# A change to a kernel

A Trainium2 kernel in raw Bass. Each change is traced through the code before it is run; then its result is given, and at the end why.

## The inputs

From the reference program:

~~~python
D_MODEL = 1024
BATCH = 1
SEQ = 256
DEPTH = 2
N_A_LAYERS = DEPTH // 2
N_B_LAYERS = DEPTH - N_A_LAYERS
D_FF = 2816
A_HEADS = 8
A_KEY_DIM = 128
A_VAL_DIM = D_MODEL // A_HEADS
A_FORGET_DIM = A_HEADS * A_KEY_DIM
A_VAL_WIDTH = A_HEADS * A_VAL_DIM
A_IN_WIDTH = 2 * A_FORGET_DIM + 2 * A_VAL_WIDTH
A_CHUNK = 64
B_WINDOWS = (128, 512, 2048)
B_DILATIONS = (1, 4, 16)
B_GROUPS = 3
B_HEADS = 16
B_HEAD_DIM = D_MODEL // B_HEADS
B_QKV_WIDTH = B_GROUPS * B_HEADS * B_HEAD_DIM
B_BLOCK = 128
NUM_BUCKETS = 32
MAX_DISTANCE = 2048
EPS = 1e-6
N_A_LAYERS_2 = DEPTH // 2
N_B_LAYERS_2 = DEPTH - N_A_LAYERS_2
HEAD_DIM = 64
SB_HEADS = D_MODEL // HEAD_DIM
SWA_Q_HEADS = D_MODEL // HEAD_DIM
SWA_KV_HEADS = 4
SWA_GROUP = SWA_Q_HEADS // SWA_KV_HEADS
WINDOW = 128
Q_BLOCK = 128
ROPE_THETA = 10000.0
RMS_EPS = 1e-6
FFN_RES_SCALE = 0.5
_drawn_inputs = setup_inputs
def setup_inputs(seed=0):
    out = dict(first_inputs(seed))
    for name, value in second_inputs(seed + 1).items():
        if name != "x":
            out[name + "_2"] = value
    return out
def setup_inputs(seed=0):
    import zlib
    import numpy as np
    out = dict(_drawn_inputs(seed))
    spreads = {}
    factors = {'k_gain': 3.381,
     'b_q_gain': 3.607,
     'ffn1_norm_2': 6.31,
     'mix_norm_2': 4.928,
     'ffn2_norm_2': 7.312,
     'kv_norm_2': 8.0,
     'swa_sinks_2': 166.074,
     'final_norm_2': 23.987}
    for name, (base, spread) in spreads.items():
        noise = np.random.default_rng([zlib.crc32(name.encode()), seed]).standard_normal(out[name].shape)
        drawn = base * np.exp(spread * noise) if base else spread * noise
        out[name] = __import__('jax').numpy.asarray(drawn.astype(out[name].dtype))
    for name, factor in factors.items():
        out[name] = (out[name] * factor).astype(out[name].dtype)
    return out
~~~

## The kernel

This version passes the check below. Parts that the changes do not touch are left out, as marked.

~~~python
import math
from contextlib import ExitStack
import numpy as np
import concourse.bass as bass
from concourse import mybir
ALU = mybir.AluOpType
ACT = mybir.ActivationFunctionType
AX = mybir.AxisListType
F32 = mybir.dt.float32
F32R = mybir.dt.float32r
I32 = mybir.dt.int32
P = 128
T = 256
D = 1024
KC = D // P
FF = 2816
FC = FF // P
FPAIRS = FC // 2
W2 = 2 * P
NPAIR = KC // 2
# ... lines 21 to 25 left out
HEADS = 16
HD = 64
GROUPS = 3
WINDOWS = (128, 512, 2048)
DILATIONS = (1, 4, 16)
# ... lines 31 to 37 stand in the diff
KV_HEADS = 4
# ... lines 39 to 46 left out
def t5_bucket(dist):
    exact = BUCKETS // 2
    large = exact + (np.log(np.maximum(dist, 1) / exact) / np.log(MAX_DISTANCE / exact) * (BUCKETS - exact)).astype(np.int32)
# ... lines 50 to 56 stand in the diff
for _name, _width in CONST_WIDTHS:
# ... lines 58 to 60 left out
def constants():
# ... lines 62 to 78 left out
    for half in range(2):
# ... lines 80 to 89 left out
    half = HD // 2
    inv_freq = np.float32(ROPE_THETA) ** (-np.arange(half, dtype=np.float32) / np.float32(half))
# ... lines 92 to 104 stand in the diff
    ctx = ExitStack()
    def sb(name, shape, dt=F32, stack=ctx):
        return stack.enter_context(nc.sbuf_tensor(name, shape, dt))
    def sem(name):
        return ctx.enter_context(nc.semaphore(name))
# ... lines 110 to 114 left out
    def stage(name, kind, count, per_fill=1):
# ... lines 116 to 136 left out
    rows = 0
# ... lines 138 to 143 left out
    updates = [
        ("input", [("g", NG(0, 0))]),
        ("down0", [("g", NG(0, 1))]),
        ("hgrn_out", [("g", NG(0, 2))]),
        ("down1", [("g", NG(1, 0)), ("k", GAIN["kv_norm"])]),
        ("down2", [("g", NG(1, 1))]),
# ... lines 150 to 158 left out
    updates = [(n, us) for n, us in updates if n == "input" or n in stages]
# ... lines 160 to 172 left out
    shift = sb("shift", [P, 8])
# ... lines 174 to 187 stand in the diff
    spare.close()
# ... lines 189 to 196 left out
    gains = sb("gains", [P, GAIN_ROWS])
# ... lines 198 to 210 left out
    r_col = sb("r_col", [P, P])
    r_diag = sb("r_diag", [P, P])
# ... lines 213 to 221 left out
    flat = lambda t: t.rearrange("p c t -> p (c t)")
    ident, ones = const("ident"), const("ones")
    region = ExitStack()
# ... lines 225 to 236 left out
    swa_mask = sb("swa_mask", [P, T], F32, region)
    region.close()
    init = ExitStack()
    x_in = sb("x_in", [P, T // P, D], F32, init)
# ... lines 241 to 247 stand in the diff
    OUT_TURNED = (0, 1, 2, 7)
    BANK_LAST = 3
# ... lines 250 to 258 left out
    evac_done = sem("evac_done")
# ... lines 260 to 271 left out
    bias_in, bias_masked, bias_made, bias_copied, bias_stored = [sem(n) for n in ("bias_in", "bias_masked", "bias_made", "bias_copied", "bias_stored")]
# ... lines 273 to 298 left out
    o_ready = sem("o_ready")
# ... lines 300 to 315 left out
    def bank_of(fill):
# ... lines 317 to 322 stand in the diff
        return hT[:, bass.ds(2 * i, 2), part, :]
    def wide(bank, part):
# ... lines 325 to 327 left out
    operand = {"g": (xg_hi, xg_lo), "k": (xk_hi, xk_lo)}
# ... lines 329 to 331 left out
    before = dict(zip(order[1:], order))
    slot0 = lambda n: (n, n // 2, n % 2, kinds[n])
    FIRST_ROWS = GAIN["kv_norm"]
    LATE_LOADS = len(GAIN) - 1 + 5
    region = ExitStack()
# ... lines 337 to 367 left out
    HG_SLOTS = HG_QFI + HG_UNITS
    HG_TICKS = HG_SLOTS + NPAIR
    HG_SCORES = 3
    HG_OUT = 2
# ... lines 372 to 378 stand in the diff
    HG_PAIRED = 6
# ... lines 380 to 401 left out
        return ap.rearrange("p (n b) -> p n b", b=2 * b)[:, :, b * second:b * second + b]
# ... lines 403 to 416 stand in the diff
    dl_rcp = sb("dl_rcp", [P, 2, 2], F32, region)
    dl_oT = [sb(f"dl_oT{n}", [P, KC, T], F32R, region) for n in range(2)]
# ... lines 419 to 425 left out
    dl_bias_in0, dl_bias_in1 = [sem(n) for n in ("dl_bias_in0", "dl_bias_in1")]
    dl_scored, dl_biased, dl_neg, dl_exp, dl_rd, dl_sc0, dl_sc1 = [
        sem(n) for n in ("dl_scored", "dl_biased", "dl_neg", "dl_exp", "dl_rd", "dl_sc0", "dl_sc1")]
    dl_turned, dl_PTd, dl_pv, dl_ohi = [sem(n) for n in ("dl_turned", "dl_PTd", "dl_pv", "dl_ohi")]
    DL_UNIT = 3 * GROUPS
    DL_UNITS = HEADS // 4
    DL_SLOTS = DL_UNIT * DL_UNITS
# ... lines 433 to 441 stand in the diff
    def dl_projected(point):
        if point == 2 * DL_SLOTS - 1:
# ... lines 444 to 447 left out
    def dl_slot(t):
        return t // DL_UNIT, t % DL_UNIT, t % DL_UNIT >= 2 * GROUPS
# ... lines 450 to 467 stand in the diff
    sk_v = sb("sk_v", [P, 2, T // P, 4 * HD], F32, region)
# ... lines 469 to 487 left out
    SK_BANK, SK_OUT = 2, 6
# ... lines 489 to 505 left out
    region = ExitStack()
# ... lines 507 to 513 left out
        sb(n, [P, 2, 2, 4], F32, region) for n in ("sw_max", "sw_nmax", "sw_sum", "sw_sink", "sw_den", "sw_rcp")]
# ... lines 515 to 524 left out
        c, odd = divmod(a, 2)
        return ps[:, SW_BANK + odd, T * c:T * (c + 1)] if tile else ps[:, SW_BANK + 2, P * a:P * (a + 1)]
    def sw_biased(u, a, tile):
        S = sw_S[:, u % 2, :]
# ... lines 529 to 536 left out
    block = ctx.enter_context(nc.Block())
# ... lines 538 to 560 left out
        def twos(name, col, skip=0, count=None):
# ... lines 562 to 612 left out
    def _(pe):
        pe.sem_inc(slot_done, 2)
        pe.sem_inc(first_half_done, 2)
        def products(n, n2, par, kind, hi, lo, fill, bank, wait_x=None, mid=None):
# ... lines 617 to 636 left out
        def value_products(n, n2, par, kind, hi, lo, fill, bank, mid=None):
# ... lines 638 to 655 left out
        def wide_products(n, n2, par, kind, moving, fill, bank, waits, first=True, last=True, chunk0=0, mid=None):
# ... lines 657 to 730 left out
        def hgrn():
# ... lines 732 to 735 left out
            def late(t):
# ... lines 737 to 756 left out
                for hd in hg_heads(t, 3):
# ... lines 758 to 763 left out
                    for half in range(2):
# ... lines 765 to 778 left out
                        E = hg_E[:, hd % HG_DEEP, LEVELS - 2, P * half:P * (half + 1)]
# ... lines 780 to 783 left out
            for t in range(HG_TICKS):
# ... lines 785 to 804 left out
                if t in HG_BIAS_AT:
                    g = HG_BIAS_AT.index(t)
                    if g:
# ... lines 808 to 815 stand in the diff
                slot = dl_projected(point)
                if slot is not None and not dl_slot(slot)[2]:
# ... lines 818 to 825 left out
                for two in dl_due(point, DL_PV):
                    u, c = divmod(two, 2)
                    pe.wait_ge(dl_PTd, 2 * two + 2)
# ... lines 829 to 875 stand in the diff
                    n = st["base"] + t
                    u, j, values = dl_slot(t)
                    hi, lo = operand["k" if values or j % 2 else "g"]
# ... lines 879 to 1076 left out
    def _(act):
        own = CONST_AT["blk64"][0]
        act.dma_start(cst[:, 0:own], io["consts"][:, 0:own]).then_inc(const_in, 16)
        rows = lambda name, n: bass.AP(io[name].tensor, 0, [[P, n], [1, P]])
        act.dma_start(rows_in[0:FIRST_ROWS, :], rows("norm_gain", FIRST_ROWS)).then_inc(rows_arrived, 16)
        nc.scalar.preload_act_table_set("natural_log_exp_and_others")
        def split_high(n, n2, par, kind, halves=(0, 1)):
# ... lines 1084 to 1086 left out
            for half in halves:
# ... lines 1088 to 1090 left out
                nc.scalar.activation(whi[:, par, off:off + size], raw[:, 2 * par + half, :size], ACT.Copy).then_inc(hi_done, 1)
        def high_x(e, m, fill):
# ... lines 1093 to 1099 stand in the diff
                act.wait_ge(ss_ready, e)
            nc.scalar.activation(squares_of[m][:, :], xpair(m), ACT.Square).then_inc(sq_done if m else acc_done, 1)
            for c in range(2 * m, 2 * m + 2) if e == LAST else ():
                col = GAIN["final_norm_2"] + c
                nc.scalar.activation(fin[:, c, :], x[:, c, :], ACT.Copy, scale=gains[:, col:col + 1]).then_inc(final_y, 1)
        def norm(e, cols=T):
# ... lines 1106 to 1151 left out
        def hgrn():
# ... lines 1153 to 1172 left out
            def late(t):
# ... lines 1174 to 1180 left out
                for u in hg_split(t):
                    act.wait_ge(hg_og, u + 1)
                    nc.scalar.activation(hg_oT[0][:, 2 * u:2 * u + 2, :], hg_out[:, 2 * u:2 * u + 2, :], ACT.Copy).then_inc(hg_ohi, 1)
                for hd in hg_heads(t, 4):
                    act.wait_ge(hg_o, hd + 1)
                    if hd:
# ... lines 1187 to 1207 stand in the diff
                    if t % 3 == 2 and t - 1 < HG_PAIRED:
# ... lines 1209 to 1258 left out
                    if t % 3 == 0:
# ... lines 1260 to 1275 stand in the diff
                    n = dl_qk_number(slot)
                    act.wait_ge(dl_ss, n + 1)
                    if n:
                        act.wait_ge(dl_qkd, n)
                    nc.scalar.activation(dl_rr[:, :], ps[:, BANK_SUM, :], ACT.Ln, scale=1.0 / HD, bias=eps[:, :]).then_inc(dl_ln, 1)
                    act.wait_ge(dl_ln, n + 1)
                    nc.scalar.activation(dl_rr[:, :], dl_rr[:, :], ACT.Exp, scale=-0.5).then_inc(dl_rrd, 1)
                for two in dl_due(point, DL_PV):
# ... lines 1284 to 1300 stand in the diff
                        load_bias(hd + 2)
# ... lines 1302 to 1312 left out
            for t in range(DL_TICKS):
                steps(2 * t)
                if t < DL_SLOTS:
                    n = st["base"] + t
                    split_high(n + 2, (n + 2) // 2, n % 2, kinds[n + 2], (0,))
                    if t == 0:
                        stage_norm("dil")
                        nc.scalar.activation(dl_blk[:, :], const("blk64"), ACT.Copy).then_inc(dl_blkr, 1)
                    turn_first = dl_slot(t)[1] > 2 * GROUPS
                    if not dl_slot(t)[2]:
                        squared(t)
                    if turn_first:
                        steps(2 * t + 1)
                    split_high(n + 2, (n + 2) // 2, n % 2, kinds[n + 2], (1,))
                    if not turn_first:
                        steps(2 * t + 1)
                else:
                    out_slot("dil_out", t - DL_SLOTS)
                    steps(2 * t + 1)
        def stick():
# ... lines 1333 to 1363 left out
                        for tile, name in ((sk_mask, "neg_mask"), (sk_ident, "ident"), (sk_suffix, "neg_suffix"), (sk_ones, "neg_ones")):
# ... lines 1365 to 1417 left out
        for half in range(2):
# ... lines 1419 to 1457 left out
    def _(dve):
        dve.sem_inc(lo_done, 4)
        dve.sem_inc(evac_done, 2)
        def split_low(n, n2, par, kind, halves=(0, 1)):
# ... lines 1462 to 1474 left out
        def low_x(e, m):
            uses = updates[e][1]
            for n, (which, col) in enumerate(uses):
                ready = xg_ready if which == "g" else xk_ready
# ... lines 1479 to 1486 stand in the diff
            if between:
# ... lines 1488 to 1500 left out
        def scaled(out, fill, e, factor=None):
            if factor is None:
                op = nc.vector.tensor_tensor(pair(out), pair(bank_of(fill)), r_of(e), ALU.mult)
# ... lines 1504 to 1515 stand in the diff
            for tt in range(T // P):
                op = nc.vector.tensor_scalar(out[:, tt, :], bank_of(fill)[:, W2 * tt:W2 * (tt + 1)], r_col[:, tt:tt + 1], None, ALU.mult)
            op.then_inc(evac_done, 1)
        def ffn(f):
            st, e = stages[f"up{f}"], reads[f"up{f}"]
            def body(i):
                p = FPAIRS * f + i
                first = isinstance(i, int) and i == 0
# ... lines 1524 to 1566 left out
        def hgrn():
# ... lines 1568 to 1601 left out
            def late(t):
                if t != HG_GATE[-1]:
                    split_outputs(t)
                for hd in hg_heads(t, 5):
                    dve.wait_ge(hg_or, hd + 1)
                    nc.vector.scalar_tensor_tensor(hg_out[:, hd, :], hg_out[:, hd, :], aux[:, HG_NORM:HG_NORM + 1], hg_rms[:, :],
                                                   ALU.mult, ALU.mult).then_inc(hg_on, 1)
                if t == HG_GATE[-1]:
                    split_outputs(t)
# ... lines 1611 to 1617 stand in the diff
                if t < HG_SLOTS:
# ... lines 1619 to 1688 left out
        def dil():
            st, e, ek = stages["dil"], reads["dil"], reads["dil"] - 1
            def steps(point):
                slot = dl_projected(point)
                if slot is not None and not dl_slot(slot)[2]:
                    n, (u, j, _) = dl_qk_number(slot), dl_slot(slot)
                    g = j // 2
                    dve.wait_ge(dl_rrd, n + 1)
                    if j % 2 == 0:
                        if u:
                            dve.wait_ge(dl_scored, 4 * u)
                        op = nc.vector.scalar_tensor_tensor(dl_q[:, g, :], dl_t[:, slot % 2, :], q_gain[:, g:g + 1],
                                                            dl_rr[:, :], ALU.mult, ALU.mult)
                    else:
                        if u > 1:
                            dve.wait_ge(dl_scored, 4 * (u - 1))
                        op = nc.vector.scalar_tensor_tensor(dl_k[:, u % 2, g, :], dl_t[:, slot % 2, :], aux[:, HG_NORM + 1 + g:HG_NORM + 2 + g],
                                                            dl_rr[:, :], ALU.mult, ALU.mult)
                    op.then_inc(dl_qkd, 1)
                for two in dl_due(point, DL_PV):
# ... lines 1709 to 1737 stand in the diff
# ... lines 1738 to 1740 left out
# ... lines 1741 to 1754 stand in the diff
# ... lines 1755 to 1757 left out
                        nc.vector.tensor_tensor(dl_sq_lo[:, :], dl_sq[:, :], dl_sq_hi[:, :].bitcast(F32), ALU.subtract).then_inc(dl_sqlo, 1)
                    split_low(n + 2, (n + 2) // 2, n % 2, kinds[n + 2], (1,))
                else:
                    out_slot("dil_out", t - DL_SLOTS)
                if t >= DL_SLOTS or dl_slot(t)[1] != 2 * GROUPS:
                    steps(2 * t + 1)
        def stick():
            st, e = stages["stick"], reads["stick"]
            def late(t):
                for u in sk_scores_at(t):
                    for odd in range(2):
                        own = slice(3 * T * odd, 3 * T * (odd + 1))
# ... lines 1770 to 1912 left out
        norm(LAST, cols=T // P, bank=BANK_LAST)
        dve.wait_ge(final_turned, 1)
        for half in range(2):
# ... lines 1916 to 1918 left out
    def _(pool):
# ... lines 1920 to 1942 left out
        def hgrn():
# ... lines 1944 to 1947 left out
            for t in range(HG_TICKS):
# ... lines 1949 to 1973 left out
                for u in hg_units(t, 0):
# ... lines 1975 to 1977 left out
                    nc.gpsimd.tensor_tensor(out, out, hg_g[:, :], ALU.mult).then_inc(hg_og, 1)
            out_stage("hgrn_out")
# ... lines 1980 to 1989 stand in the diff
        def swa_kv():
            st = stages["swa_kv"]
            pool.wait_ge(evac_done, st["fill"] + 3)
# ... lines 1993 to 2023 left out
INPUTS = [
    "x", "norm_gain", "ffn_w_in", "ffn_w_out", "a_w_in", "a_lb_logits", "a_out_gain", "a_w_out", "kv_norm", "w_kv",
    "k_gain", "b_w_q", "b_q_gain", "b_w_o", "rel_bias", "ffn1_norm_2", "ffn1_w_in_2", "ffn1_w_out_2",
# ... lines 2027 to 2045 stand in the diff
# ... lines 2046 to 2048 left out
~~~

## The check

Each version is built for the chip and then run in the instruction-level simulator with its race detector on. The run must end, and the outputs must be finite and agree with the reference within bounds. A version can fail by a data race, a semaphore race, a deadlock, NaN or inf, wrong values, a read of memory that it has not written, or a refusal by the build. The simulator fills memory that was never written with NaN and refuses most reads of bytes that still belong to an earlier tile. The race detector takes semaphore waits and drains, with what follows from them, as order. Queue order serves between TensorE's matmuls and transposes, except in the row-tile case below; on another engine it does not order a compute instruction's write after an earlier compute instruction's read, whatever the distance. It also counts as data races, when nothing orders them, two engines on one PSUM bank and 32-partition quadrant, reads included; two matmuls from different row tiles of one tiling mode into one bank and quadrant; and two Pool instructions in which different Q7 cores both read or both write the same 16 partitions, the cores being counted from each operand's start partition. A wait on an engine's compute instruction covers its earlier compute instructions. Most reads of SBUF or PSUM bytes last written under another tensor's name are refused, padding included.

## Change 1, to the kernel above

~~~diff
--- before.py
+++ after.py
@@ -31,7 +31,12 @@
 BUCKETS = 32
 MAX_DISTANCE = 2048
 QKV = GROUPS * HEADS * HD
-SWAPPED = 1
+CLASSES = 4
+OF_CLASS = T // CLASSES
+SHIFTS = 2 * CLASSES - 1
+BIAS_AT = ((0, SHIFTS * P), (SHIFTS * P, P), (SHIFTS * P + P, P))
+BIAS_COLS = (SHIFTS + 2) * P
+BIAS_PRODUCTS = (((0, 0, 2 * T),), ((0, 2 * T, SHIFTS * P),), ((1, SHIFTS * P, (SHIFTS + 1) * P), (2, (SHIFTS + 1) * P, BIAS_COLS)))
 A_HEADS = 8
 LEVELS = 8
 HALF_BLOCK = P // 2
@@ -50,7 +55,7 @@
     return np.where(dist < exact, dist, np.minimum(large, BUCKETS - 1)).astype(np.int32)
 CONST_WIDTHS = [
     ("ident", P), ("ones", P), ("blk64", P), ("neg_suffix", P), ("neg_ones", P), ("rot", P), ("dup0", P), ("dup1", P),
-    ("neg_mask", P), ("hg_mask", (LEVELS - 1) * P), ("swa_mask", T), ("cos", T), ("sin", T), ("onehot", GROUPS * 3 * P),
+    ("neg_mask", P), ("hg_mask", (LEVELS - 1) * P), ("swa_mask", T), ("cos", T), ("sin", T), ("onehot", BIAS_COLS),
 ]
 CONST_AT = {}
 _at = 0
@@ -92,13 +97,13 @@
     angle = np.arange(T, dtype=np.float32)[None, :] * inv_freq[i % half][:, None]
     put("cos", np.cos(angle, dtype=np.float32))
     put("sin", np.sin(angle, dtype=np.float32))
-    onehot = np.zeros((BUCKETS + 1, GROUPS, 3 * P), np.float32)
-    dist = T - 1 - np.arange(3 * P)
-    for g, (w, dil) in enumerate(zip(WINDOWS, DILATIONS)):
+    onehot = np.zeros((BUCKETS + 1, BIAS_COLS), np.float32)
+    for (w, dil), (first, cols) in zip(zip(WINDOWS, DILATIONS), BIAS_AT):
+        dist = T - CLASSES - CLASSES * (np.arange(cols) % P) + (CLASSES - 1 - np.arange(cols) // P if dil == 1 else 0)
         valid = (dist >= 0) & (dist <= w) & (dist % dil == 0)
         bucket = t5_bucket(np.maximum(dist, 0))
-        onehot[bucket[valid], g, np.nonzero(valid)[0]] = 1.0
-        onehot[BUCKETS, g] = ~valid
+        onehot[bucket[valid], first + np.nonzero(valid)[0]] = 1.0
+        onehot[BUCKETS, first:first + cols] = ~valid
     put("onehot", onehot)
     return c
 def build_program(nc, io, upto=None):
@@ -174,14 +179,17 @@
     x = sb("x", [P, KC, T])
     xg = sb("xg", [P, KC, 2, T], F32R)
     xg_hi, xg_lo = [xg[:, :, n, :] for n in range(2)]
-    ROW = 3 * P
     REPEAT = P // HEADS
-    BIAS_STORES = 4 * GROUPS
+    NEAR_ROW, FAR_ROW, FAR_STEP = SHIFTS * P, 2 * P, 2 * P + OF_CLASS
+    NEAR_SECOND, FAR_SECOND = OF_CLASS * (NEAR_ROW - 1) + P, OF_CLASS * (FAR_STEP - 1)
+    NEAR_HEAD, FAR_HEAD = NEAR_SECOND + OF_CLASS * NEAR_ROW, P * FAR_STEP
+    FAR_TABLE = HEADS * NEAR_HEAD
+    BIAS_STORES = 4
     spare = ExitStack()
-    bias_rows = sb("bias_rows", [P, GROUPS, ROW], F32, spare)
+    bias_rows = sb("bias_rows", [P, BIAS_COLS], F32, spare)
     rbx = sb("rbx", [BUCKETS + 1, GROUPS * HEADS], F32, spare)
     rbx8 = sb("rbx8", [BUCKETS + 1, GROUPS * P], F32, spare)
-    onehot = sb("onehot", [BUCKETS + 1, GROUPS * ROW], F32, spare)
+    onehot = sb("onehot", [BUCKETS + 1, BIAS_COLS], F32, spare)
     rows_late = sb("rows_late", [P, P], F32, spare)
     aux_in = sb("aux_in", [P, P], F32, spare)
     hg_mask = sb("hg_mask", [P, LEVELS - 1, P], F32, spare)
@@ -241,7 +249,7 @@
     rows_in = sb("rows_in", [P, P], F32, init)
     out_sb = sb("out_sb", [P, T // P, D], F32, init)
     init.close()
-    bias_dram = nc.dram_tensor("bias_by_distance", (GROUPS * HEADS * P * ROW,), F32, kind="Internal").ap()
+    bias_dram = nc.dram_tensor("bias_by_distance", (HEADS * (NEAR_HEAD + FAR_HEAD),), F32, kind="Internal").ap()
     ps = ctx.enter_context(nc.psum_tensor("ps", [P, 8, 2 * T], F32))
     UP_BANKS, DOWN_BANKS = (3, 0), (3, 5)
     X_BANKS = (0, 1, 5, 6)
@@ -317,6 +325,16 @@
         return ps[:, fill % 2, :]
     def pair(ap):
         return ap.rearrange("p (c t) -> p c t", c=2)
+    def by_class(ap):
+        return ap.rearrange("p (c i k) -> p c k i", c=2, k=CLASSES)
+    def classes(ap):
+        return ap.rearrange("p (c k i) -> p c k i", c=2, k=CLASSES)
+    def ordered(ap, e, which):
+        if updates[e][0] != "down1":
+            return ap
+        return ap.rearrange("p (k i) -> p i k", k=CLASSES) if which == "k" else ap.rearrange("p (i k) -> p i k", k=CLASSES)
+    def class_tokens(ap, tile):
+        return ap.rearrange("p (i a r) -> p a r i", a=2, r=2)[:, tile, :, :]
     def r_of(e):
         return r[:, e % 2:e % 2 + 1, :].broadcast_to([P, 2, T])
     def hidden(i, part):
@@ -372,7 +390,7 @@
     HG_VBANK = 7
     HG_BIAS_BANK = 6
     HG_BIAS_AT = (8, 10, 12)
-    HG_BIAS = 8
+    HG_STORE_AT = (12, 13, 14)
     HG_NORM = 2 * A_HEADS
     HG_START = (2, 3, 5, 6, 8, 9, 11, 12)
     HG_GATE = tuple(max(HG_QFI + u + 1, HG_START[2 * u + 1] + 5) for u in range(HG_UNITS))
@@ -403,14 +421,16 @@
     hg_all = ps[:, HG_SCORES:HG_SCORES + 3, :].rearrange("p b n -> p (b n)")
     HG_OWN = (LEVELS - 1) * P
     HG_CROSS = HG_OWN + T
+    DL_TILE = T + P
     region = ExitStack()
     dl_t = sb("dl_t", [P, 2, 2 * T], F32, region)
     dl_q = sb("dl_q", [P, GROUPS, 2 * T], F32, region)
     dl_k = sb("dl_k", [P, 2, GROUPS, 2 * T], F32, region)
-    dl_v = sb("dl_v", [P, 2, GROUPS, T // P, 4 * HD], F32, region)
-    dl_bias = sb("dl_bias", [P, 2, GROUPS, T], F32, region)
-    dl_S = sb("dl_S", [P, 2, 3 * GROUPS * P], F32, region)
-    dl_PT = sb("dl_PT", [P, 2, 3 * GROUPS * P], F32, region)
+    dl_v = sb("dl_v", [P, 2, T // P, 4 * HD], F32, region)
+    dl_w = sb("dl_w", [P, 2, CLASSES, 4 * HD], F32, region)
+    dl_bias = sb("dl_bias", [P, 2, 2 * DL_TILE], F32, region)
+    dl_S = sb("dl_S", [P, 2, 2 * DL_TILE], F32, region)
+    dl_PT = sb("dl_PT", [P, 2, 2 * DL_TILE], F32, region)
     dl_max = sb("dl_max", [P, 2, 2], F32, region)
     dl_nmax = sb("dl_nmax", [P, 2, 2], F32, region)
     dl_sum = sb("dl_sum", [P, 2, 2], F32, region)
@@ -433,9 +453,9 @@
     DL_TICKS = DL_SLOTS + NPAIR
     DL_BANK = 3
     DL_OUT = 7
-    DL_SCORES = (13, 14, 16, 18)
-    DL_SCALE = (14, 15, 17, 19)
-    DL_TURN = (15, 17, 19, 21)
+    DL_SCORES = (13, 17)
+    DL_SCALE = (14, 18)
+    DL_TURN = (16, 20)
     DL_PV = (19, 22)
     def dl_due(point, steps):
         return [len(steps) * u + a for u in range(DL_UNITS) for a, at_half in enumerate(steps) if point == 2 * DL_UNIT * u + at_half]
@@ -450,18 +470,25 @@
     def dl_qk_number(t):
         u, j, _ = dl_slot(t)
         return 2 * GROUPS * u + min(j, 2 * GROUPS)
-    def dl_blocks(ap, keys):
-        at0 = 0 if keys == T else GROUPS * T
-        return ap[:, at0:at0 + GROUPS * keys].rearrange("p (g k) -> p g k", g=GROUPS)
-    dl_ps = ps[:, DL_BANK:DL_BANK + 3, :].rearrange("p b n -> p (b n)")[:, 0:3 * GROUPS * P]
-    def dl_paired(hd):
-        return hd < HEADS - 2
-    def dl_scores(hd, keys):
-        at0, bank = 0 if keys == T else T, DL_BANK + (hd % 2 and dl_paired(hd))
-        return ps[:, bank:bank + GROUPS, at0:at0 + keys]
-    def dl_rows(a, g):
-        odd = (a + (g == SWAPPED)) % 2
-        return slice(HD * odd, HD * (odd + 1))
+    def dl_heads(point, steps):
+        return [hd for two in dl_due(point, steps) for hd in (2 * two, 2 * two + 1)]
+    def dl_probs(ap, tile):
+        return ap[:, 0:DL_TILE] if tile else ap[:, DL_TILE:2 * DL_TILE]
+    def dl_near(tile):
+        return 0 if tile else P
+    def dl_far(tile):
+        return T if tile else 0
+    def dl_split(hd, tile):
+        return hd == HEADS - 1 and tile == 0
+    def dl_scores(hd, tile):
+        if dl_split(hd, tile):
+            return ps[:, DL_BANK:DL_BANK + 3, DL_TILE:]
+        return ps[:, DL_BANK + 2 * (hd % 2) + 1 - tile, 0:DL_TILE].rearrange("p (b n) -> p b n", b=3)
+    dl_all = ps[:, DL_BANK:DL_BANK + 3, :].rearrange("p b n -> p (b n)")
+    def dl_turned_out(hd):
+        return dl_all[:, 2 * DL_TILE * (hd % 2):2 * DL_TILE * (hd % 2 + 1)]
+    def dl_rows(hd):
+        return slice(HD * (hd % 2), HD * (hd % 2 + 1))
     region = ExitStack()
     sk_q = sb("sk_q", [P, 2, 2 * T], F32, region)
     sk_k = sb("sk_k", [P, 2, 2 * T], F32, region)
@@ -808,8 +835,11 @@
                         pe.wait_ge(bias_copied, g)
                     else:
                         pe.wait_ge(bias_masked, 2)
-                    nc.tensor.matmul(ps[:, HG_BIAS_BANK, 0:ROW], rbx8[:, P * g:P * (g + 1)], onehot[:, ROW * g:ROW * (g + 1)],
-                                     start=True, stop=True).then_inc(bias_made, 1)
+                    for group, first, end in BIAS_PRODUCTS[g]:
+                        at0 = first - BIAS_PRODUCTS[g][0][1]
+                        mm = nc.tensor.matmul(ps[:, HG_BIAS_BANK, at0:at0 + end - first], rbx8[:, P * group:P * (group + 1)], onehot[:, first:end],
+                                              start=True, stop=True)
+                    mm.then_inc(bias_made, 1)
         def dil():
             st, e, ek = stages["dil"], reads["dil"], reads["dil"] - 1
             def steps(point):
@@ -829,47 +859,76 @@
                     pe.wait_ge(evac_done, st["fill"] + DL_UNIT * u + DL_UNIT - 1 + 3)
                     if c == 0 and u:
                         pe.wait_ge(o_ready, 8 + 2 * u)
-                    for g in range(GROUPS):
-                        for tile in range(2):
-                            for odd in range(2):
-                                v = dl_v[:, u % 2, g, tile, HD * (2 * c + odd):HD * (2 * c + odd + 1)]
-                                at0, n = (T * g, T) if tile == 0 else (GROUPS * T + P * g, P)
-                                mm = nc.tensor.matmul(ps[HD * odd:HD * (odd + 1), DL_OUT, T * (c + 1) - n:T * (c + 1)], v,
-                                                      dl_PT[:, odd, at0:at0 + n], start=g == 0 and tile == 0 and c == 0,
-                                                      stop=g == GROUPS - 1 and tile == 1, tile_position=(0, HD * odd), skip_group_check=True)
+                    for tile in range(2):
+                        for odd in range(2):
+                            v = dl_v[:, u % 2, tile, HD * (2 * c + odd):HD * (2 * c + odd + 1)]
+                            nc.tensor.matmul(ps[HD * odd:HD * (odd + 1), DL_OUT, T * c:T * (c + 1)], v, dl_PT[:, odd, T * tile:T * (tile + 1)],
+                                             start=c == 0 and tile == 0, stop=False, tile_position=(0, HD * odd), skip_group_check=True)
+                    for kind in range(CLASSES):
+                        at0 = OF_CLASS * kind
+                        for odd in range(2):
+                            w = dl_w[:, u % 2, kind, HD * (2 * c + odd):HD * (2 * c + odd + 1)]
+                            mm = nc.tensor.matmul(ps[HD * odd:HD * (odd + 1), DL_OUT, T * c + at0:T * c + at0 + OF_CLASS], w,
+                                                  dl_PT[:, odd, 2 * T + at0:2 * T + at0 + OF_CLASS], start=False, stop=kind == CLASSES - 1,
+                                                  tile_position=(0, HD * odd), skip_group_check=True)
                     mm.then_inc(dl_pv, 1)
-                for hd in dl_due(point, DL_TURN):
-                    u = hd // 4
+                for hd in dl_heads(point, DL_TURN):
                     pe.wait_ge(dl_sc0, hd + 1)
                     pe.wait_ge(dl_sc1, hd + 1)
-                    pe.wait_ge(dl_biased, 2 * min(hd + 2, 4 * u + 4))
-                    if hd:
-                        pe.wait_ge(dl_PTd, hd)
-                    S = dl_S[:, hd % 2, :]
-                    for g in range(GROUPS):
-                        for out, own in ((T * g, dl_blocks(S, P)[:, g, :]), (T * g + P, dl_blocks(S, T)[:, g, 0:P]),
-                                         (GROUPS * T + P * g, dl_blocks(S, T)[:, g, P:T])):
-                            tr = nc.tensor.transpose(dl_ps[:, out:out + P], own, ident)
+                    pe.wait_ge(dl_biased, 2 * (hd - hd % 2 + 2))
+                    if hd > 1:
+                        pe.wait_ge(dl_PTd, hd - hd % 2)
+                    out = dl_turned_out(hd)
+                    for tile in range(2):
+                        probs = dl_probs(dl_S[:, hd % 2, :], tile)
+                        for half in range(2):
+                            near = dl_near(tile) + P * half
+                            nc.tensor.transpose(out[:, T * half + P * tile:T * half + P * (tile + 1)], probs[:, near:near + P], ident)
+                        tr = nc.tensor.transpose(out[:, 2 * T + P * tile:2 * T + P * (tile + 1)],
+                                                 probs[:, dl_far(tile):dl_far(tile) + P], ident)
                     tr.then_inc(dl_turned, 1)
-                for hd in dl_due(point, DL_SCORES):
-                    u, a = divmod(hd, 4)
+                for two in dl_due(point, DL_SCORES):
+                    u, c = divmod(two, 2)
                     pe.wait_ge(dl_qkd, 2 * GROUPS * (u + 1))
-                    if hd:
-                        pe.wait_ge(dl_biased, 2 * hd)
-                    if hd > 1 or a > 1:
-                        pe.wait_ge(dl_PTd, hd if a == 0 else hd - 1)
-                    first = T * (a // 2)
-                    own, alone = ((hd, 0), (hd, SWAPPED)), ((hd, 2),)
-                    if dl_paired(hd):
-                        alone = () if a % 2 else ((hd, 2), (hd + 1, 2))
-                    for pairs in (own, alone):
-                        for tile, keys in ((1, T), (0, P)):
-                            for head, g in pairs:
-                                rows = dl_rows(head % 4, g)
-                                mm = nc.tensor.matmul(dl_scores(head, keys)[:, g, :], dl_q[rows, g, first + P * tile:first + P * (tile + 1)],
-                                                      dl_k[rows, u % 2, g, first:first + keys], start=True, stop=True,
-                                                      tile_position=(rows.start, 0))
-                    mm.then_inc(dl_scored, 1)
+                    if two:
+                        pe.wait_ge(dl_PTd, 2 * two)
+                    def near(hd, tile, half=None):
+                        rows, first = dl_rows(hd), T * c
+                        queries = dl_q[rows, 0, first + P * tile:first + P * (tile + 1)]
+                        if half is None:
+                            out, keys = ps[:, DL_BANK + 2 * (hd % 2) + 1 - tile, dl_near(tile):dl_near(tile) + T], dl_k[rows, u % 2, 0, first:first + T]
+                        else:
+                            out, keys = dl_scores(hd, tile)[:, 1 + half, :], dl_k[rows, u % 2, 0, first + P * half:first + P * (half + 1)]
+                        return nc.tensor.matmul(out, queries, keys, start=True, stop=True, tile_position=(rows.start, 0))
+                    def far(hds, tile):
+                        for g in range(1, GROUPS):
+                            for half in range(2):
+                                for hd in hds:
+                                    rows, at0 = dl_rows(hd), T * c + OF_CLASS * (2 * tile + half)
+                                    bank = DL_BANK if dl_split(hd, tile) else DL_BANK + 2 * (hd % 2) + 1 - tile
+                                    cols = (DL_TILE if dl_split(hd, tile) else dl_far(tile)) + OF_CLASS * (g - 1)
+                                    mm = nc.tensor.matmul(ps[HD * half:HD * (half + 1), bank, cols:cols + OF_CLASS],
+                                                          dl_q[rows, g, at0:at0 + OF_CLASS], dl_k[rows, u % 2, g, at0:at0 + OF_CLASS],
+                                                          start=True, stop=True, tile_position=(rows.start, HD * half))
+                        return mm
+                    even, odd = 2 * two, 2 * two + 1
+                    if odd < HEADS - 1:
+                        for tile in (1, 0):
+                            near(even, tile)
+                            near(odd, tile)
+                        far((even, odd), 1)
+                        far((even, odd), 0).then_inc(dl_scored, 2)
+                    else:
+                        near(even, 1)
+                        near(odd, 1)
+                        near(even, 0)
+                        far((odd,), 1)
+                        far((even,), 1)
+                        far((even,), 0).then_inc(dl_scored, 1)
+                        pe.wait_ge(dl_scored, even + 1)
+                        far((odd,), 0)
+                        near(odd, 0, 0)
+                        near(odd, 0, 1).then_inc(dl_scored, 1)
             pe.wait_ge(xk_ready, k_before[ek] + KC)
             for t in range(DL_TICKS):
                 if t < DL_SLOTS:
@@ -1093,7 +1152,7 @@
             act.wait_ge(evac_done, fill + 3)
             for which, col in updates[e][1]:
                 for c in range(2 * m, 2 * m + 2):
-                    nc.scalar.activation(operand[which][0][:, c, :], x[:, c, :], ACT.Copy,
+                    nc.scalar.activation(ordered(operand[which][0][:, c, :], e, which), ordered(x[:, c, :], e, ""), ACT.Copy,
                                          scale=gains[:, col + c:col + c + 1]).then_inc(xhi_done, 1)
             act.wait_ge(acc_done, NPAIR * e)
             if m == 0 and e:
@@ -1187,21 +1246,24 @@
                         act.wait_ge(hg_oss, hd)
                     nc.scalar.activation(hg_osq[:, :], ps[:, HG_OUT, 0:T], ACT.Square).then_inc(hg_os2, 1)
                     nc.scalar.activation(hg_out[:, hd, :], ps[:, HG_OUT, 0:T], ACT.Copy).then_inc(hg_oc, 1)
-            def store_bias(g, quarter):
-                rows = REPEAT // 2
-                act.dma_start(bass.AP(bias_dram.tensor, HEADS * P * ROW * g + rows * ROW * quarter, [[4 * rows * ROW, P], [ROW, rows], [1, ROW]]),
-                              bias_rows[:, g:g + 1, :].broadcast_to([P, rows, ROW])).then_inc(bias_stored, 16)
+            def store_bias(at0, row, first, head, step):
+                act.dma_start(bass.AP(bias_dram.tensor, first, [[head, HEADS], [step, OF_CLASS], [1, row]]),
+                              bias_rows[0:HEADS, at0:at0 + row].unsqueeze(1).broadcast_to([HEADS, OF_CLASS, row])).then_inc(bias_stored, 16)
             at_mask = CONST_AT["hg_mask"][0]
             act.dma_start(hg_mask[:, :, :].rearrange("p l t -> p (l t)"), io["consts"][:, at_mask:at_mask + (LEVELS - 1) * P]).then_inc(hg_mask_in, 16)
             for t in range(HG_TICKS):
                 if t == 1:
                     act.wait_ge(lb_steps, 2)
                     nc.scalar.activation(lbt[:, 0:2, :], lbt[:, 0:2, :], ACT.Exp).then_inc(lb_exp, 1)
-                for nth in range(BIAS_STORES):
-                    if t == min(HG_BIAS + 2 + nth, HG_TICKS - 4 + nth // 3):
-                        if nth % 4 == 0:
-                            act.wait_ge(bias_copied, nth // 4 + 1)
-                        store_bias(nth // 4, nth % 4)
+                if t == HG_STORE_AT[0]:
+                    act.wait_ge(bias_copied, 2)
+                    store_bias(0, NEAR_ROW, 0, NEAR_HEAD, NEAR_ROW)
+                if t == HG_STORE_AT[1]:
+                    store_bias(0, NEAR_ROW, NEAR_SECOND, NEAR_HEAD, NEAR_ROW)
+                if t == HG_STORE_AT[2]:
+                    act.wait_ge(bias_copied, GROUPS)
+                    for half in range(2):
+                        store_bias(NEAR_ROW, FAR_ROW, FAR_TABLE + FAR_SECOND * half, FAR_HEAD, FAR_STEP)
                 if t < HG_SLOTS:
                     u, j = hg_slot(t)
                     n = st["base"] + t
@@ -1260,16 +1322,23 @@
                         decays(t)
                     if t - 1 in HG_BIAS_AT:
                         g = HG_BIAS_AT.index(t - 1)
+                        first, end = BIAS_PRODUCTS[g][0][1], BIAS_PRODUCTS[g][-1][2]
                         act.wait_ge(bias_made, g + 1)
-                        nc.scalar.activation(bias_rows[:, g, :], ps[:, HG_BIAS_BANK, 0:ROW], ACT.Copy).then_inc(bias_copied, 1)
+                        nc.scalar.activation(bias_rows[:, first:end], ps[:, HG_BIAS_BANK, 0:end - first], ACT.Copy).then_inc(bias_copied, 1)
                 else:
                     late(t)
                     out_slot("hgrn_out", t - HG_SLOTS)
         def dil():
             st = stages["dil"]
             def load_bias(hd):
-                src = bass.AP(bias_dram.tensor, hd * P * ROW + P - 1, [[ROW - 1, P], [HEADS * P * ROW, GROUPS], [1, T]])
-                act.dma_start(dl_bias[:, hd % 2, :, :], src).then_inc((dl_bias_in0, dl_bias_in1)[hd % 2], 16)
+                arrived = (dl_bias_in0, dl_bias_in1)[hd % 2]
+                for block in range(2):
+                    near = bass.AP(bias_dram.tensor, hd * NEAR_HEAD + P * (1 + 2 * block) + OF_CLASS - 1,
+                                   [[NEAR_ROW - 1, P], [P, CLASSES], [1, OF_CLASS]])
+                    act.dma_start(dl_bias[:, hd % 2, DL_TILE * block:DL_TILE * block + T].rearrange("p (k j) -> p k j", k=CLASSES),
+                                  near).then_inc(arrived, 16)
+                far = bass.AP(bias_dram.tensor, FAR_TABLE + hd * FAR_HEAD + OF_CLASS - 1, [[FAR_STEP - 1, P], [P, 2], [1, OF_CLASS]])
+                act.dma_start(dl_bias[:, hd % 2, T:T + P].rearrange("p (g x) -> p g x", g=2), far).then_inc(arrived, 16)
             def steps(point):
                 slot = dl_projected(point)
                 if slot is not None and not dl_slot(slot)[2]:
@@ -1284,17 +1353,17 @@
                     u, c = divmod(two, 2)
                     if c == 1:
                         act.wait_ge(dl_pv, two + 1)
-                        nc.scalar.activation(flat(dl_oT[0][:, 2 * u:2 * u + 2, :]), ps[:, DL_OUT, :], ACT.Copy).then_inc(dl_ohi, 1)
-                for hd in dl_due(point, DL_TURN):
+                        nc.scalar.activation(by_class(flat(dl_oT[0][:, 2 * u:2 * u + 2, :])), classes(ps[:, DL_OUT, :]), ACT.Copy).then_inc(dl_ohi, 1)
+                for hd in dl_heads(point, DL_TURN):
                     act.wait_ge(dl_turned, hd + 1)
                     if hd > 1:
                         act.wait_ge(dl_pv, hd // 2)
-                    nc.scalar.activation(dl_PT[:, hd % 2, :], dl_ps, ACT.Copy).then_inc(dl_PTd, 1)
-                for hd in dl_due(point, DL_SCORES):
+                    nc.scalar.activation(dl_PT[:, hd % 2, :], dl_turned_out(hd), ACT.Copy).then_inc(dl_PTd, 1)
+                for hd in dl_heads(point, DL_SCORES):
                     act.wait_ge(dl_neg, hd + 1)
-                    S = dl_S[:, hd % 2, :]
-                    for tile, keys in ((1, T), (0, P)):
-                        ex = nc.scalar.activation(dl_blocks(S, keys), dl_blocks(S, keys), ACT.Exp, bias=dl_nmax[:, hd % 2, tile:tile + 1],
+                    for tile in (1, 0):
+                        probs = dl_probs(dl_S[:, hd % 2, :], tile)
+                        ex = nc.scalar.activation(probs, probs, ACT.Exp, bias=dl_nmax[:, hd % 2, tile:tile + 1],
                                                   accum_out=dl_sum[:, hd % 2, tile:tile + 1])
                     ex.then_inc(dl_exp, 1)
                     if hd + 2 < HEADS:
@@ -1479,8 +1548,8 @@
                 for c in range(2):
                     dve.wait_ge(xhi_done, g_before[e] + k_before[e] + 2 * (len(uses) * m + n) + c + 1)
                     hi, lo = [o[:, 2 * m + c, :] for o in operand[which]]
-                    nc.vector.scalar_tensor_tensor(lo, x[:, 2 * m + c, :], gains[:, col + 2 * m + c:col + 2 * m + c + 1],
-                                                   hi.bitcast(F32), ALU.mult, ALU.subtract).then_inc(ready, 1)
+                    nc.vector.scalar_tensor_tensor(ordered(lo, e, which), ordered(x[:, 2 * m + c, :], e, ""), gains[:, col + 2 * m + c:col + 2 * m + c + 1],
+                                                   ordered(hi.bitcast(F32), e, which), ALU.mult, ALU.subtract).then_inc(ready, 1)
         def norm(e, between=None, cols=T, bank=BANK_SUM):
             dve.wait_ge(ss_ready, e + 1)
             nc.vector.tensor_scalar(ms[:, 0:cols], ps[:, bank, 0:cols], 1.0 / D, EPS, ALU.mult, ALU.add).then_inc(ms_ready, 1)
@@ -1504,12 +1573,24 @@
             else:
                 op = nc.vector.scalar_tensor_tensor(pair(out), pair(bank_of(fill)), factor, r_of(e), ALU.mult, ALU.mult)
             op.then_inc(evac_done, 1)
-        def norm_columns(nth, e):
+        def class_values(g, u, fill):
+            for tile in range(2):
+                for half in range(2):
+                    rows, out = slice(HD * half, HD * (half + 1)), slice(HD * (g - 1), HD * g)
+                    op = nc.vector.tensor_scalar(dl_w[out, u % 2, 2 * tile + half, :], bank_of(fill)[rows, W2 * tile:W2 * (tile + 1)],
+                                                 r_col[rows, tile:tile + 1], None, ALU.mult)
+            op.then_inc(evac_done, 1)
+        def scaled_classes(out, source, e):
+            across = r[:, e % 2, :].rearrange("p (i k) -> p k i", k=CLASSES).unsqueeze(1).broadcast_to([P, 2, CLASSES, OF_CLASS])
+            nc.vector.tensor_tensor(classes(out), source, across, ALU.mult).then_inc(evac_done, 1)
+        def norm_columns(nth, e, by_classes=False):
             dve.wait_ge(r_ready, e + 1)
             for tt in range(T // P):
                 if tt or nth:
                     dve.wait_ge(r_col_ready, T // P * nth + tt)
-                nc.vector.tensor_tensor_reduce(r_diag[:, :], r[:, e % 2, P * tt:P * (tt + 1)], ident, 1.0, 0.0, ALU.mult, ALU.max,
+                halves = lambda ap: ap.rearrange("p (r i) -> p r i", r=2)
+                own = class_tokens(r[:, e % 2, :], tt) if by_classes else halves(r[:, e % 2, P * tt:P * (tt + 1)])
+                nc.vector.tensor_tensor_reduce(halves(r_diag[:, :]), own, halves(ident), 1.0, 0.0, ALU.mult, ALU.max,
                                                r_col[:, tt:tt + 1]).then_inc(r_col_ready, 1)
             dve.wait_ge(r_col_ready, T // P * (nth + 1))
         def scaled_values(out, fill):
@@ -1611,7 +1692,8 @@
             nc.vector.memset(rbx[BUCKETS:BUCKETS + 1, :], NEG).then_inc(bias_masked, 1)
             dve.wait_ge(bias_in, 32)
             dve.wait_ge(bias_masked, 1)
-            nc.vector.tensor_copy(rbx8[:, :].rearrange("p (n k) -> p n k", k=REPEAT), rbx[:, :].unsqueeze(2).broadcast_to([BUCKETS + 1, GROUPS * HEADS, REPEAT])).then_inc(bias_masked, 1)
+            nc.vector.tensor_copy(rbx8[:, :].rearrange("p (g k h) -> p g k h", g=GROUPS, k=REPEAT),
+                                  rbx[:, :].rearrange("p (g h) -> p g h", g=GROUPS).unsqueeze(2).broadcast_to([BUCKETS + 1, GROUPS, REPEAT, HEADS])).then_inc(bias_masked, 1)
             stage_norm("hgrn", lambda: split_low(*ahead_of(st, 0, 0), (0,)))
             norm_columns(0, e)
             for t in range(HG_TICKS):
@@ -1709,29 +1791,30 @@
                     u, c = divmod(two, 2)
                     if c == 1:
                         dve.wait_ge(dl_ohi, u + 1)
-                        nc.vector.tensor_tensor(flat(dl_oT[1][:, 2 * u:2 * u + 2, :]), ps[:, DL_OUT, :],
-                                                flat(dl_oT[0][:, 2 * u:2 * u + 2, :]).bitcast(F32), ALU.subtract).then_inc(o_ready, 2)
-                for hd in dl_due(point, DL_SCALE):
+                        nc.vector.tensor_tensor(by_class(flat(dl_oT[1][:, 2 * u:2 * u + 2, :])), classes(ps[:, DL_OUT, :]),
+                                                by_class(flat(dl_oT[0][:, 2 * u:2 * u + 2, :]).bitcast(F32)), ALU.subtract).then_inc(o_ready, 2)
+                for hd in dl_heads(point, DL_SCALE):
                     dve.wait_ge(dl_exp, hd + 1)
                     nc.vector.reciprocal(dl_rcp[:, hd % 2, :], dl_sum[:, hd % 2, :]).then_inc(dl_rd, 1)
                     dve.wait_ge(dl_rd, hd + 1)
-                    own = dl_S[:, hd % 2, 0:GROUPS * T]
+                    own = dl_probs(dl_S[:, hd % 2, :], 1)
                     nc.vector.tensor_scalar(own, own, dl_rcp[:, hd % 2, 1:2], None, ALU.mult).then_inc(dl_sc1, 1)
-                for hd in dl_due(point, DL_SCORES):
+                for hd in dl_heads(point, DL_SCORES):
                     dve.wait_ge(dl_scored, hd + 1)
-                    dve.wait_ge((dl_bias_in0, dl_bias_in1)[hd % 2], 16 * (hd // 2 + 1))
+                    dve.wait_ge((dl_bias_in0, dl_bias_in1)[hd % 2], 48 * (hd // 2 + 1))
                     if hd > 1:
                         dve.wait_ge(dl_turned, hd - 1)
-                    S = dl_S[:, hd % 2, :]
-                    for tile, keys in ((1, T), (0, P)):
-                        nc.vector.tensor_tensor_reduce(dl_blocks(S, keys), dl_scores(hd, keys), dl_bias[:, hd % 2, :, T - keys:T],
+                    for tile in (1, 0):
+                        blocks = lambda ap: ap.rearrange("p (b n) -> p b n", b=3)
+                        bias = dl_bias[:, hd % 2, 0:DL_TILE] if tile else dl_bias[:, hd % 2, T:T + DL_TILE]
+                        nc.vector.tensor_tensor_reduce(blocks(dl_probs(dl_S[:, hd % 2, :], tile)), dl_scores(hd, tile), blocks(bias),
                                                        1.0, -3.0e38, ALU.add, ALU.max, dl_max[:, hd % 2, tile:tile + 1]).then_inc(dl_biased, 1)
                     dve.wait_ge(dl_biased, 2 * hd + 2)
                     nc.vector.tensor_scalar(dl_nmax[:, hd % 2, :], dl_max[:, hd % 2, :], -1.0, None, ALU.mult).then_inc(dl_neg, 1)
             nc.vector.tensor_scalar(q_gain[:, :], aux[:, HG_NORM + 1 + GROUPS:HG_NORM + 1 + 2 * GROUPS], HD ** -0.5, None, ALU.mult).then_inc(q_gain_ready, 1)
             dve.wait_ge(q_gain_ready, 1)
             stage_norm("dil", lambda: split_low(*ahead_of(st, 0, 0), (0,)))
-            norm_columns(1, ek)
+            norm_columns(1, ek, by_classes=True)
             for t in range(DL_TICKS):
                 steps(2 * t)
                 if t < DL_SLOTS:
@@ -1741,14 +1824,17 @@
                     if values:
                         if u > 1:
                             dve.wait_ge(dl_pv, 2 * (u - 1))
-                        scaled_values(dl_v[:, u % 2, j - 2 * GROUPS, :, :], st["fill"] + t)
                         if j == 2 * GROUPS:
+                            scaled_values(dl_v[:, u % 2, :, :], st["fill"] + t)
                             steps(2 * t + 1)
+                        else:
+                            class_values(j - 2 * GROUPS, u, st["fill"] + t)
                     else:
                         earlier = [s for s in range(t) if s % 2 == t % 2 and not dl_slot(s)[2]]
                         if earlier:
                             dve.wait_ge(dl_sqd, dl_qk_number(earlier[-1]) + 1)
-                        scaled(dl_t[:, t % 2, :], st["fill"] + t, ek if j % 2 else e)
+                        bank = bank_of(st["fill"] + t)
+                        scaled_classes(dl_t[:, t % 2, :], classes(bank) if j % 2 else by_class(bank), ek if j % 2 else e)
                     split_low(n + 2, (n + 2) // 2, n % 2, kinds[n + 2], (0,) if t else ())
                     if not values:
                         s = dl_qk_number(t)
@@ -1980,10 +2066,10 @@
         def dil():
             st = stages["dil"]
             for point in range(2 * DL_TICKS):
-                for hd in dl_due(point, DL_SCALE):
+                for hd in dl_heads(point, DL_SCALE):
                     pool.wait_ge(dl_rd, hd + 1)
-                    own = dl_S[:, hd % 2, GROUPS * T:]
-                    nc.gpsimd.tensor_tensor(own, own, dl_rcp[:, hd % 2, 0:1].broadcast_to([P, GROUPS * P]), ALU.mult).then_inc(dl_sc0, 1)
+                    own = dl_probs(dl_S[:, hd % 2, :], 0)
+                    nc.gpsimd.tensor_tensor(own, own, dl_rcp[:, hd % 2, 0:1].broadcast_to([P, DL_TILE]), ALU.mult).then_inc(dl_sc0, 1)
             out_stage("dil_out")
         def stick():
             out_stage("stick_out")
@@ -2027,19 +2113,11 @@
     "mix_norm_2", "ffn2_norm_2", "ffn2_w_in_2", "ffn2_w_out_2", "sb_w_qkv_2", "sb_w_o_2", "kv_norm_2", "kv_w_2",
     "swa_w_q_2", "swa_sinks_2", "swa_w_o_2", "final_norm_2",
 ]
-def swapped_heads(w):
-    w = np.array(w)
-    at0 = SWAPPED * HEADS * HD
-    group = w[..., at0:at0 + HEADS * HD]
-    w[..., at0:at0 + HEADS * HD] = group.reshape(*group.shape[:-1], HEADS // 2, 2, HD)[..., ::-1, :].reshape(group.shape)
-    return w
 def kernel(**inputs):
     import concourse.bacc as bacc
     from concourse.bass_utils import run_bass_kernel_spmd
     nc = bacc.Bacc("TRN2", target_bir_lowering=False, num_devices=1)
     arrays = {name: np.ascontiguousarray(inputs[name]) for name in INPUTS}
-    for name in ("b_w_q", "w_kv"):
-        arrays[name] = swapped_heads(arrays[name])
     arrays["consts"] = constants()
     io = {name: nc.dram_tensor(f"in_{name}", a.shape, F32, kind="ExternalInput").ap() for name, a in arrays.items()}
     io["out"] = nc.dram_tensor("out", (1, T, D), F32, kind="ExternalOutput").ap()
~~~

### Trace

1. Hunks in order.
 - Constants: `SWAPPED` goes; `CLASSES`=4, `OF_CLASS`=64, `SHIFTS`=7, `BIAS_COLS`=1152 arrive; `onehot` is rebuilt.
 - SBUF and DRAM: `bias_rows`, `bias_dram` are reshaped; `BIAS_STORES` 12 becomes 4.
 - Helpers: `by_class`, `classes`, `ordered`, `class_tokens`; `HG_STORE_AT`.
 - Dil tiles: `dl_v` shrinks, `dl_w` is new, `dl_bias`, `dl_S`, `dl_PT` are relaid; schedules go to two heads per point; score and transpose banks are remapped in 3 to 6.
 - PE: bias products in bank 6, PV, transposes, scores.
 - ACT: ordered x copies, bias stores and loads, PT copies, exps. DVE: class-ordered low parts, `class_values`, `scaled_classes`, `norm_columns`, bias add, scale. Pool: tile 0 scale.
 - Host: `swapped_heads` removed.

2. Are the bias tables read where they were written? Near: rows of 896, first store at 0 with 64 rows to 57344, second at 64*895+128 = 57408. A load steps 895 per partition. Partition 64 with block 0 starts at 128+63+57280 = 57471, which is 63 past the second store: one class lower, as half 1 of a tile needs. The largest column is 6*128+126 = 894, below 896. The head stride 57408+57344 leaves no overlap. Far: 63*320+256 = 20416, exactly where the second store begins; 319*64 = 20416 is partition 64's start. Its largest column is 128+126 = 254, below 256. No unwritten gap is read.

3. Is the distance right? Column 63-iq+ik gives `T - CLASSES - CLASSES*(...)` = 252-252+4(iq-ik). Shift s adds 3-s = kq-kk. Tile 1 half 0 has kq=2, so s=1+kk, base 128: block 0. Tile 0 has s=3+kk, base 384: block 1. Both match. In `dl_bias`, tile 1 reads 0:384 (near, far) and tile 0 reads 256:640 (far, near), which agrees with `dl_near(0)`=128. Three loads of 16 per head match `48 * (hd // 2 + 1)`, with one parity semaphore per slot; head hd+2 is loaded after `dl_neg` of hd.

4. Bias production: products are 512, 384, and 128+128 columns, each within bank 6. The second `start=True` of the third clears bits and not data, so the first half stays, as the Trainium skill's PSUM page states. Copies occur at t=9, 11, 13; the stores at 12 and 14 wait for 2 and 3 copies. `rbx8` has h fastest, so `bias_rows[0:HEADS]` holds one head per partition.

5. Class order of operands: `xk` is written as (k i); keys therefore use `classes(bank)` and r through "p (i k) -> p k i". Queries come in token order and use `by_class`. `class_tokens` picks token 4i+2a+r for tile a, which is the row order of the value products. `class_values` puts group g at partitions 64(g-1) of `dl_w`, for class 2*tile+half; PV reads the same class with `dl_PT` columns 2T+64*kind. Far scores put classes on partition halves, and the transpose yields exactly (g, key) by (class, query). All of `dl_w` is written by g=1 and g=2 before PV waits for the unit's last evacuation. The new reads have a source.

6. PV flags: `start=c == 0 and tile == 0`, for odd 0 and 1, clears bank 7 in partitions 0-63 and 64-127. Later c=1 columns find clear bits and overwrite. The far products add onto set bits. This closes.

7. Ordinary score pair, two=0: near even goes to banks 3 and 4, near odd to 5 and 6; far joins the same banks. Row tile 0 stays in 3 and 4, row tile 64 in 5 and 6, so no two row tiles share a bank. For two=1, `dl_PTd` >= 2 comes first; a PT copy follows transposes that waited for `dl_biased` of both heads, so the banks are free.

8. Does the transpose pair share a bank between engines? `dl_turned_out(hd)` is `dl_all[:, 768*(hd%2):768*(hd%2+1)]`. Head 0 takes 0:768, bank 3 whole and bank 4 columns 0:256. Head 1 takes 768:1536, bank 4 columns 256:512 and bank 5 whole. Bank 4 belongs to both.

9. Order at the first turn point, 16, `dl_heads` gives heads 0, 1. PE transposes head 0 with `tr.then_inc(dl_turned, 1)`. ACT passes `act.wait_ge(dl_turned, hd + 1)` at 1 and copies `dl_turned_out(0)`, reading bank 4 on all 128 partitions. PE for head 1 waits `dl_sc0` >= 2, `dl_sc1` >= 2 and `dl_biased` >= 4. The only candidate, `if hd > 1: pe.wait_ge(dl_PTd, hd - hd % 2)`, is skipped at hd=1. Could the scale waits order it? `dl_sc1` follows `dl_exp` >= 2 and `dl_sc0` follows `dl_rd`; both depend on the exps of point 13, which ACT issues before its head 0 copy of point 16. Neither follows from the copy. So ACT's read of bank 4 and PE's writes to bank 4 are unordered.

10. A middle trip, heads 6 and 7: head 7 waits `dl_PTd` >= 6, which covers heads 0 to 5 and not the copy of head 6. The last trip, heads 14 and 15, waits for 14 and leaves head 14's copy open. The same pair is open in every trip. Disjoint columns do not help: the PSUM page guards by bank and quadrant, and the check counts this as a data race.

11. Last score pair, two=7: `far((even,), 0).then_inc(dl_scored, 1)` makes 15, and `pe.wait_ge(dl_scored, even + 1)` waits only for PE's own work. It separates row tile 0 from row tile 64, but then `far((odd,), 0)` writes bank 3 columns 384:512 and `near(odd, 0, 0)` writes bank 4. DVE on `dve.wait_ge(dl_scored, hd + 1)` = 15 reads head 14 from banks 3 and 4. No `dl_biased` wait stands between, so this is a second unordered bank pair.

12. Does anything stop the run earlier? Far matmuls use K=64, M=64 at tile positions whose row and column equal the operand starts, 0 or 64. The new views have at most three free dims. Pool touches only SBUF. `dl_v` plus `dl_w` is 2560 elements against 3072 before, and `dl_S` and `dl_PT` shrink. `class_values` moves 64 partitions between starts 0 and 64; the Trainium skill does not say that this is refused. Waits for `dl_scored` reach 16, with increments 7*2+1+1, so no cycle shows.

13. Weighing: the numerics, tables and counts agree. The race of step 9 is met first, at heads 0 and 1, and follows from the printed waits on any schedule; step 11 comes later with heads 14 and 15. The forecast is a data race through PSUM bank 4 between PE's transposes of the odd head and ACT's copy of the even head.

Verdict before the run: it fails with a data race (chance of passing: 5 in 100).

### Result

The version failed with a data race.

~~~text
PsumBankConflict: PSUM bank conflict (core 0): Activation READ(ps) and the earlier PE WRITE(ps) both use PSUM bank 4, partitions 0-31, and nothing orders them: the earlier instruction is PE instruction #4891 and engine Activation is only synchronized with PE instructions through #4887.
Prior Instruction I-5104 :  PE Matmult out=[dt.float32@ps_set+2432:[[4096, 128], [1, 128]]] in=[dt.float32@cst_set:[[1152, 128], [1, 128]], dt.float32@dl_S_set+768:[[1536, 128], [1, 128]]] start_tensor_calc=True stop_tensor_calc=True is_transpose=True tile_size=(128, 128) tile_position=(0, 0) 
Current Instruction I-12336 : ACT Activation wait:S[dl_turned]>=1 out=[dt.float32@dl_PT_set:[[1536, 128], [1, 768]]] in=[dt.float32@ps_set+1536:[[4096, 128], [1, 768]], 0, 1, 0] func=ActivationFunctionType.Copy  update:S[dl_PTd]++1
~~~

## Trying a fix

Steps 8 and 9 found this: PE #4891, head 1's fourth transpose (`ps` 2432, bank 4), against Activation's read at 1536, synchronized only through #4887. Each copy must precede the next head's transposes. Step 11's last-pair slip needs `dl_biased`; ACT's order at point 17 also needs mending.

~~~diff
--- before.py
+++ after.py
@@ -877,6 +877,6 @@
                     pe.wait_ge(dl_sc1, hd + 1)
                     pe.wait_ge(dl_biased, 2 * (hd - hd % 2 + 2))
-                    if hd > 1:
-                        pe.wait_ge(dl_PTd, hd - hd % 2)
+                    if hd:
+                        pe.wait_ge(dl_PTd, hd)
                     out = dl_turned_out(hd)
                     for tile in range(2):
@@ -927,4 +927,5 @@
                         far((even,), 0).then_inc(dl_scored, 1)
                         pe.wait_ge(dl_scored, even + 1)
+                        pe.wait_ge(dl_biased, 2 * even + 2)
                         far((odd,), 0)
                         near(odd, 0, 0)
@@ -1388,5 +1389,5 @@
                         stage_norm("dil")
                         nc.scalar.activation(dl_blk[:, :], const("blk64"), ACT.Copy).then_inc(dl_blkr, 1)
-                    turn_first = dl_slot(t)[1] > 2 * GROUPS
+                    turn_first = dl_slot(t)[1] == 2 * GROUPS + 1
                     if not dl_slot(t)[2]:
                         squared(t)
~~~

`dl_PTd` >= `hd` orders every copy before the next transposes; `dl_biased` >= 30 frees banks 3 and 4 for head 15. At slot 8, ACT's exps wait for `dl_neg` before `split_high` half 1, while DVE likely needs that half before making `dl_neg`; the third edit breaks this hidden cycle. The new risk is a cycle at point 71 if PE takes that step before slot 35's products, which left-out lines decide. A pass is likelier than not. Chance of passing: 72 in 100.

The patched version passed the check.

The pass bears out the first two edits together, in the simulator only. They cure the race by order. Given up is the overlap of an even head's copy with the odd head's transposes, and of head 14's bias add with head 15's last scores. `pe.wait_ge(dl_scored, even + 1)` now looks redundant. The `turn_first` edit rests on left-out `split_low` lines; no run tested it alone or showed a deadlock.

## Why change 1 failed

The deciding rule stands in the check text and in the PSUM page of the Trainium skill: two engines may not be in one bank and quadrant at once, even at disjoint columns. Before the change one head was turned per point, behind `if hd: pe.wait_ge(dl_PTd, hd)`. On a chip, an overlap raises `PSUM_COLLISION` and the reader mostly gets wrong data.

The trace in hindsight. The forecast was right, by the right cause: steps 8 and 9 decided it.

Step 12 is false in "`dl_v` plus `dl_w` is 2560 elements against 3072 before": 2·2·256 = 1024 plus 2·4·256 = 2048 makes 3072, equal to before. Step 2 leaves the base out of "319*64 = 20416 is partition 64's start": the far load begins at `OF_CLASS - 1`, so partition 64 starts at 20479, 63 past the start of the second store, and the conclusion stands.

Step 11's second fault stands in the printed code, but no run reached it; the patched version closes it with the wait for `dl_biased` before `far((odd,), 0)`. The doubt on `class_values` moving 64 partitions between starts 0 and 64 is settled for the build and the simulator, since the patched version keeps those lines and passed. Step 12 looks for a cycle only in the `dl_scored` counts. It does not compare where ACT and DVE take point 17 within slot 8, and whether that order could deadlock was not shown by a run.

To carry over. When two heads that were turned one at a time are turned back to back, divide each head's PSUM range by the 512-element bank. For every bank in which both touch the same 32-partition quadrant, look for a wait ordering the second head's writes against the first head's reader on the other engine. The same holds for any two engines that reuse a bank, as in step 11.
